# Two-layer trunk of SSD and attention mixers with gated feed-forward blocks

A Trainium2 kernel in raw Bass, and a series of changes to it. Each change is traced through the code, then its result is given.

The kernel streams the weights through a ring of four `raw` buffers, one unit at a time; ACT rounds each piece to `hi`, DVE subtracts to get `lo`, and the tensor engine forms three products per tile from the high and low parts. Inputs are transposed by the tensor engine into one of four PSUM banks, scaled by `input_gain` on DVE into one of two `hg` buffers, copied to `aT_hi` by ACT and completed to `aT_lo` by `input_lo` on DVE. `PLAN` lists the side steps of each unit, and `USES` numbers those that take a bank, which fixes the bank and the `bank_full` and `bank_read` counts. All ordering across engines comes from explicit semaphores such as `hg`, `aT_hi`, `hi_ready`, `lo_ready`, `unit_used`, `x_ssq` and `nat_normed`. The products of a column block accumulate in `acc`, whose completion `acc_done` and `unit_used` announce.

## The inputs

The reference program's inputs, by name, type and shape:

~~~text
x: float32 [1, 256, 1024]
mem: float32 [1, 256, 1024]
mix_norm_g: float32 [2, 1024]
ffn_norm_g: float32 [2, 1024]
mem_norm_g: float32 [1024]
mem_w_kv: float32 [2, 1024, 1024]
mem_q_norm_g: float32 [2, 128]
mem_k_norm_g: float32 [2, 128]
ssd_w_in: float32 [1, 1024, 4632]
ssd_conv_w: float32 [1, 4, 2560]
ssd_conv_b: float32 [1, 2560]
ssd_dt_bias: float32 [1, 24]
ssd_a_log: float32 [1, 24]
ssd_d: float32 [1, 24]
ssd_norm_g: float32 [1, 1536]
ssd_w_out: float32 [1, 2048, 1024]
sb_w_in: float32 [1, 1024, 5120]
sb_q_norm_g: float32 [1, 128]
sb_k_norm_g: float32 [1, 128]
sb_w_out: float32 [1, 2048, 1024]
ffn_w_gate_up: float32 [2, 1024, 5632]
ffn_w_down: float32 [2, 2816, 1024]
~~~

## The kernel

This version passes the check below. Parts that the changes do not touch are left out, as marked.

~~~python
from contextlib import ExitStack
import concourse.bass as bass
from concourse import mybir
P = 128
SEQ, D, MEM = 256, 1024, 256
TOK = SEQ // P
KT = D // P
MIX = 2 * D
MEM_W = MIX // 4
MEM_HEADS = 4
INNER = MIX - MEM_W
GROUPS, STATE, HP = 4, 128, 64
HEADS = INNER // HP
HPG = HEADS // GROUPS
GW = INNER // GROUPS
CONV = 4
CONV_DIM = INNER + 2 * GROUPS * STATE
SB_HEADS = INNER // P
FFN = ((-(-8 * D // 3) + 255) // 256) * 256
EPS = 1e-6
FT = CONV_DIM // P
MT = MIX // P
HT = FFN // P
SCALE = float(P) ** -0.5
RING = 4
COLS = 512
UNIT_KT = 4
QM0 = INNER + CONV_DIM
DTQ = (HEADS + MEM_W) // 2
XB = INNER
# ... lines 31 to 37 left out
FFN_BLOCKS = FFN // 256
OUT0_ROWS = [12, 0, 14, 2, 4, 6, 8, 10]
OUT1_ROWS = [12, 14, 0, 2, 4, 6, 8, 10]
DOWN_ROWS = list(range(0, HT, 2))
# ... lines 42 to 49 left out
UNITS = U_DOWN1 + len(DOWN_ROWS)
U_SEG = 17
# ... lines 52 to 59 left out
GC = [(g, c) for g in range(GROUPS) for c in range(TOK)]
HEAD_NORMS = ["qm0", "km0", "km1", "qm1", "k0", "k1", "k2", "q0", "q1", "q2"]
PLAN = {u: [] for u in range(-1, UNITS)}
def _plan():
    def at(u, *steps):
        PLAN[u] += steps
    def block_end(name):
        names = [n for n, _, _ in IN0]
        if name in names:
            return U_IN0 + 2 * names.index(name) + 1
        return U_IN1 + 2 * [n for n, _, _ in IN1].index(name) + 1
    def input_transposes(u, p):
        at(u, *[("xT", p, t, h) for t in range(TOK) for h in range(2)])
    at(-1, ("par", 0))
    input_transposes(-1, 0)
    at(1, ("par", 1))
    at(4, ("dt",))
    at(6, ("cs",))
    at(7, ("hT", "qm0", 0), ("hT", "qm0", 1), ("memnorm",))
    at(8, ("csT",))
    for i, u in enumerate((2, 8, 10, 12, 14)):
        for h in range(2):
            at(u + h, ("xb", i, h))
            if i >= 3:
                continue
            at((u if i else 6) + h + 1, ("silu", i, h))
        if i == 0:
            at(7, ("memT", 0, 0), ("memT", 0, 1))
        elif i == 1:
            at(9, ("memT", 1, 0), ("memT", 1, 1))
        elif i == 2:
            at(11, ("Bn",))
        elif i == 3:
            at(12, ("G", 0), ("G", 1))
        if i >= 3:
            at(u + 1, ("xsn", i - 3, 0), ("xsn", i - 3, 1), ("silu", i, 0))
            if i == 3:
                at(u + 2, ("silu", i, 1))
    at(16, ("silu", 4, 1))
    at(17, ("xsn", 2, 0), ("xsn", 2, 1))
    at(17, ("hT", "km0", 0), ("hT", "km0", 1))
    for i in range(len(GC) + 2):
        if 1 <= i <= len(GC):
# ... lines 103 to 107 left out
    def memory_attention(l, u_scores, u_p, u_o):
        for u, (hp, t) in zip(u_scores, [(0, 0), (0, 1), (1, 0), (1, 1)]):
            at(u, ("sc", l, hp, t))
            at(u + 1, ("pn", l, hp, t))
        for hp in range(2):
            at(u_p[2 * hp], ("pT", l, 2 * hp))
            at(u_p[2 * hp + 1], ("pT", l, 2 * hp + 1))
            at(u_o[hp], ("mo", l, hp))
        for steps in PLAN.values():
            if ("mo", l, 0) in steps and ("pT", l, 2) in steps:
                assert steps.index(("mo", l, 0)) < steps.index(("pT", l, 2))
# ... lines 119 to 125 left out
    for l, u in ((0, U_FFN0), (1, U_FFN1)):
        for j in range(FFN_BLOCKS):
            at(u + 2 * j + 2, ("ffnT", l, j))
    input_transposes(U_IN1 - 1, 2)
    u = block_end("v0") + 1
    pairs = SB_HEADS // 2
    for i in range(pairs + 1):
        if i < pairs:
            at(u + 2 * i, ("z", 2 * i), ("z", 2 * i + 1))
            at(u + 2 * i + 1, ("zd", 2 * i), ("zd", 2 * i + 1))
        if i > 0:
            b = 2 * i - 1
            at(u + 2 * i, ("sps", b), ("C", b - 1), ("C", b))
            at(u + 2 * i + 1, ("O", b - 1), ("O", b))
    for n in ("qm1", "k0", "k1", "k2", "q0", "q1", "q2"):
        at(block_end(n) + 2, ("hT", n, 0), ("hT", n, 1))
    k = block_end("qm1") + 4
    memory_attention(1, (k, k + 2, k + 2, k + 4), (k + 5, k + 5, k + 8, k + 8), (k + 6, k + 12))
    for n in HEAD_NORMS:
        at(block_end("dtq1" if n == "qm0" else n) + 1, ("hn", n))
    input_transposes(U_FFN1 - 1, 3)
_plan()
NO_BANK = ("gate", "silu", "seg", "segm", "pn", "dt", "memnorm", "sps", "zd", "hn")
EARLY, MIDDLE = ("seg", "pn", "zd", "sps", "hn"), ("segm",)
USES = {s: i for i, s in enumerate(s for u in sorted(PLAN) for s in PLAN[u] if s[0] not in NO_BANK)}
NAT = {"B": ("xb", 0, 1), "qm0": ("hT", "qm0", 1), "C": ("xb", 1, 1), "xs0": ("xb", 2, 1),
       "xs1": ("xb", 3, 1), "xs2": ("xb", 4, 1), "km0": ("hT", "km0", 1), "km1": ("hT", "km1", 1)}
NAT.update({n: ("hT", n, 1) for n in ("qm1", "k0", "k1", "k2", "q0", "q1", "q2")})
NAT_ORDER = list(NAT)
assert HEAD_NORMS == [n for n in NAT_ORDER if n[0] in "kq"]
CONV_TILES = [12, 16, 0, 4, 8]
def trunk(nc, x, mem, mix_norm_g, ffn_norm_g, mem_norm_g, mem_w_kv, mem_q_norm_g, mem_k_norm_g,
          ssd_w_in, ssd_conv_w, ssd_conv_b, ssd_dt_bias, ssd_a_log, ssd_d, ssd_norm_g, ssd_w_out,
          sb_w_in, sb_q_norm_g, sb_k_norm_g, sb_w_out, ffn_w_gate_up, ffn_w_down, out):
    F, R, I32 = mybir.dt.float32, mybir.dt.float32r, mybir.dt.int32
    ACT, ALU, AX = mybir.ActivationFunctionType, mybir.AluOpType, mybir.AxisListType
    ctx = ExitStack()
    with ctx:
        def sb(name, shape, dt=F):
            return ctx.enter_context(nc.sbuf_tensor(name, shape, dt))
        def under(specs):
            guards = [nc.sbuf_tensor(*s) for s in specs]
            made = [g.__enter__() for g in guards]
            for g in reversed(guards):
                g.__exit__(None, None, None)
            return made
        UW = UNIT_KT * COLS
# ... lines 173 to 188 left out
        ROWS_A, ROWS_B = 80 + 20 + 8, 16 + 12 + 6
# ... lines 190 to 195 left out
        def cols(n):
            taken[0] += n
            return small[:, taken[0] - n:taken[0]]
# ... lines 199 to 236 left out
        def qmT(l, h):
            return qmT0[:, h:h + 2, :] if l == 0 else hg[h // 2].rearrange("p (a b) t -> p a (b t)", a=2)
        acc = [[ctx.enter_context(nc.psum_tensor(f"acc{i}{j}", [P, COLS], F)) for j in range(2)]
               for i in range(2)]
        bank = [ctx.enter_context(nc.psum_tensor(f"bank{i}", [P, COLS], F)) for i in range(4)]
        cs_rows = nc.dram_tensor("cs_rows", (TOK * GROUPS, HPG * P), F, kind="Internal").ap()
        sems = {}
        def S(name):
            if name not in sems:
                sems[name] = ctx.enter_context(nc.semaphore(name))
            return sems[name]
# ... lines 248 to 252 left out
        bank_read = [S(f"bank_read{i}") for i in range(4)]
        def col_unit(w, c0, width, half):
            rows = w[half * UNIT_KT * P:(half + 1) * UNIT_KT * P, c0:c0 + width]
            return rows.rearrange("(t p) n -> p t n", p=P)
        def gate_up_unit(l, j, half):
            return [col_unit(ffn_w_gate_up[l], g * FFN + j * 256, 256, half) for g in range(2)]
        def row_unit(w, kt):
            return w[kt * P:(kt + 2) * P, :].rearrange("(t p) n -> p t n", p=P)
        SRC = []
# ... lines 262 to 271 left out
        LANDED = []
        for u, (src, _) in enumerate(SRC):
            LANDED.append((LANDED[u - RING] if u >= RING else 0) + 16 * (2 if isinstance(src, list) else 1))
        PIECES = [2 if u < 2 else 1 for u in range(UNITS)]
        def split_count(u, piece):
            return sum(PIECES[:u]) + piece + 1
        def piece_cols(u, piece):
            n = SRC[u][1] // PIECES[u]
            return slice(piece * n, (piece + 1) * n)
        def wait_landed(eng, u, piece):
            if piece == 0:
                eng.wait_ge(raw_landed[u % RING], LANDED[u])
            else:
                eng.wait_ge(S(f"raw_rest{u}"), 16)
        ENDS = {}
# ... lines 287 to 300 left out
        def wait_acc(eng, u, j, rows_j=None):
            kind, a = ENDS[u][:2]
            if j == (3 if kind == "rows" else 1):
                eng.wait_ge(unit_used, u + 1)
            else:
                eng.wait_ge(acc_done, done_before[a] + j + 1)
        ROWS_AT = [A_OUT0, A_DOWN0, A_OUT1, A_DOWN1]
        MODE = {}
# ... lines 309 to 317 left out
        def wait_acc_read(eng, a, j):
            eng.wait_ge(acc_free[a % 2], col_free[a] - TOK + j + 1)
        def T(step):
            return bank[USES[step] % 4]
        def wait_full(eng, step):
            eng.wait_ge(bank_full[USES[step] % 4], USES[step] // 4 + 1)
        def wait_read(eng, step):
            eng.wait_ge(bank_read[USES[step] % 4], USES[step] // 4 + 1)
        def filled(step, ins):
            ins.then_inc(bank_full[USES[step] % 4], 1)
        def read(step, ins):
            ins.then_inc(bank_read[USES[step] % 4], 1)
        BLOCK_ACC = {n: A_IN0 + i for i, (n, _, _) in enumerate(IN0)}
        BLOCK_ACC.update({n: A_IN1 + i for i, (n, _, _) in enumerate(IN1)})
        def natb(name):
            return nat[NAT_ORDER.index(name) % 2]
        def each(ap, n):
            return ap.unsqueeze(2).broadcast_to([P, ap.shape[1], n])
        def whole(ap, k):
            return ap.unsqueeze(1).broadcast_to([P, k, ap.shape[1]])
        def heads_of(c, g, n=HPG, first=0):
            at = c * HEADS + g * HPG + first
            return slice(at, at + n)
        def conv_w(j, ft):
            return vcol[:, j * FT + ft:j * FT + ft + 1]
        def conv_b(ft):
            return vcol[:, 80 + ft:81 + ft]
        MIX_G = ROWS_A + ROWS_B
        XT_GAIN = [MIX_G, ROWS_A, MIX_G + KT, ROWS_A + KT, 100]
        NORM_G = ROWS_A + 16
        MQ, MK, SQ_, SK_ = ROWS_A + 28, ROWS_A + 30, ROWS_A + 32, ROWS_A + 33
        def xt_index(step):
            if step[0] == "memT":
                return 4 + 2 * step[1] + step[2]
            _, p, t, h = step
            return (0 if p == 0 else 4 + 4 * p) + 2 * t + h
        def weights(h):
            c = slice(0, SEQ) if h % 2 == 0 else slice(SEQ, SEQ + P)
            return lsb[:, h // 2 % 2 * 2:h // 2 % 2 * 2 + 2, c]
        SC_ORDER = [(l, hp, t) for l in range(2) for hp in range(2) for t in range(TOK)]
        block = ctx.enter_context(nc.Block())
        @block.sync
        def _(sp):
            def x_in(t):
                for h in range(2):
                    c = slice(h * COLS, (h + 1) * COLS)
                    sp.dma_start(xr[:, t, c], x[0, t * P:(t + 1) * P, c]).then_inc(S(f"x_landed{t}{h}"), 16)
            def cs_out():
                wait_read(sp, ("csT",))
                sp.dma_start(cs_rows.rearrange("k (h t) -> (k h) t", h=HPG),
                             vrow[0:TOK * HEADS, 2, :]).then_inc(S("cs_rows_written"), 16)
            def decays_in(i):
                g, c = GC[i]
                sp.wait_ge(S("cs_rows_written"), 16)
                if i >= 3:
                    wait_full(sp, ("yd", *GC[i - 3]))
                k = c * GROUPS + g
                sp.dma_start(segs[i % 3].rearrange("p h t -> p (h t)"),
                             cs_rows[k:k + 1, :].broadcast_to([P, HPG * P])).then_inc(S(f"decays_landed{i % 3}"), 16)
            def piece_in(u, piece):
                src, n = SRC[u]
                dst = raw[u][:, 0:n].rearrange("p (t n) -> p t n", t=UNIT_KT)
                kk = slice(piece * 2, piece * 2 + 2)
                sem = S(f"raw_rest{u}") if piece else raw_landed[u]
                sp.dma_start(dst[:, kk, :], src[:, kk, :]).then_inc(sem, 16)
            x_in(0)
            piece_in(0, 0)
            x_in(1)
            piece_in(0, 1)
            piece_in(1, 0)
            piece_in(1, 1)
            for u in range(2, UNITS):
                if u == RING + 3:
                    for t in range(TOK):
                        sp.dma_start(memn[:, t, :], mem[0, t * P:(t + 1) * P, :]).then_inc(S("mem_landed"), 16)
                src, n = SRC[u]
                if u >= RING:
                    sp.wait_ge(unit_used, u - RING + 1)
                srcs = src if isinstance(src, list) else [src]
                dst = raw[u % RING][:, 0:n].rearrange("p (t g n) -> p t g n", t=srcs[0].shape[1], g=len(srcs))
                for g, part in enumerate(srcs):
                    sp.dma_start(dst[:, :, g, :], part).then_inc(raw_landed[u % RING], 16)
                if u == 8 + RING:
                    cs_out()
                if U_SEG - 1 <= u - RING < U_SEG - 1 + len(GC):
                    decays_in(u - RING - U_SEG + 1)
# ... lines 404 to 451 left out
            def diag_mask(v):
                return nc.gpsimd.tensor_tensor(v, v, whole(tlt[:], 2), ALU.mult)
# ... lines 454 to 472 left out
        def _(act):
            made = [0]
            def link(ins):
                made[0] += 1
                ins.then_inc(S("act_seq"), 1)
                act.wait_ge(S("act_seq"), made[0])
            def f(out_, in_, func=ACT.Copy, **k):
                return nc.scalar.activation(out_, in_, func, **k)
            act.dma_start(vrow[0:16, 2, :], mix_norm_g.rearrange("l (f p) -> (l f) p", p=P)).then_inc(S("gain_landed"), 16)
            act.preload_act_table_set("natural_log_exp_and_others")
            split_at = [0]
            def split_piece(v, piece):
                c = piece_cols(v, piece)
                wait_landed(act, v, piece)
                f(hi[v % RING][:, c], raw[v % RING][:, c]).then_inc(hi_ready, 1)
            def split_to(u):
                while split_at[0] < min(u, UNITS):
                    for piece in range(PIECES[split_at[0]]):
                        split_piece(split_at[0], piece)
                    split_at[0] += 1
            def first_inputs():
                split_piece(0, 0)
                for h in range(2):
                    step_xT(("xT", 0, 0, h))
                split_piece(0, 1)
                for h in range(2):
                    step_xT(("xT", 0, 1, h))
                split_at[0] = 1
                split_to(3)
            ssq_sums = [0]
            def sum_squares(p, src):
                i = ssq_sums[0]
                for t in range(TOK):
                    f(sq[:], src[:, t, :], ACT.Square, accum_out=ssq_x[:, t:t + 1]).then_inc(S("x_ssq"), 1)
                    act.wait_ge(S("x_ssq"), TOK * i + t + 1)
                ssq_sums[0] += 1
            def end_block(u, a, name, width):
                rs = rstd_x[4 if name[1:2] == "m" and name[0] in "kv" else (0 if u < U_OUT0 else 2)]
                if name == "B":
                    act.wait_ge(S("rstd"), 1)
                if name == "km0":
                    act.wait_ge(S("rstd"), 2)
                if name == "qm1":
                    act.wait_ge(S("rstd"), 4)
                if name in NAT_ORDER and NAT_ORDER.index(name) >= 2:
                    wait_full(act, NAT[NAT_ORDER[NAT_ORDER.index(name) - 2]])
                for t in range(TOK):
# ... lines 520 to 538 left out
                if name in HEAD_NORMS:
# ... lines 540 to 542 left out
                    if i:
                        act.wait_ge(S("nat_normed"), i)
                    f(sq[:], natb(name)[:].rearrange("p t n -> p (t n)"), ACT.Square).then_inc(S("squares"), 1)
            def dt_scan():
                act.wait_ge(S("dt_biased"), 1)
                link(f(dta, dtv, ACT.Abs))
                link(f(dta, dta, ACT.Exp, scale=-1.0))
                f(dta, dta, ACT.Ln, bias=1.0).then_inc(S("dt_log"), 1)
                act.wait_ge(S("head_vectors_landed"), 48)
                f(alog_b, alog_b, ACT.Exp).then_inc(S("dt_log"), 1)
            def step_xT(step):
                i = xt_index(step)
                mem_ = step[0] == "memT"
                t, h = step[-2:]
                dst = (mT_hi if mem_ else aT_hi)[:, 4 * h:4 * h + 4, t * P:(t + 1) * P]
                act.wait_ge(S("hg"), i + 1)
                f(dst, hg[i % 2]).then_inc(S("aT_hi"), 1)
            def conv_first(i, h):
                step, n = ("xb", i, h), 2 * i + h
                ft = CONV_TILES[i] + 2 * h
                wait_full(act, step)
                if n == 0:
                    wait_read(act, ("par", 1))
                if n >= 2:
                    act.wait_ge(S("conv_silu"), n - 1)
                for q in range(2):
                    last = f(conv[n % 2][:, q, :], T(step)[:, q * SEQ:(q + 1) * SEQ], ACT.Identity,
                             scale=conv_w(3, ft + q), bias=conv_b(ft + q))
                last.then_inc(S("conv_first"), 1)
            def conv_silu(i, h):
                wait_read(act, ("xb", i, h))
                if i >= 3 and h == 0:
                    wait_full(act, ("xsn", i - 3, 1))
                dst = bcT[:, 4 * i + 2 * h:4 * i + 2 * h + 2, :] if i < 2 else xsT[:, 2 * h:2 * h + 2, :]
                f(dst, conv[h][:], ACT.Silu).then_inc(S("conv_silu"), 1)
            def steps(step):
                kind = step[0]
                if kind in ("xT", "memT"):
                    step_xT(step)
                elif kind == "dt":
                    dt_scan()
                elif kind == "memnorm":
                    act.wait_ge(S("mem_landed"), 32)
                    sum_squares(4, memn)
                elif kind == "cs":
                    wait_read(act, step)
                    f(dte, dte, ACT.Exp).then_inc(S("cs_exp"), 1)
                    f(ecs, cs[:, HEADS:2 * HEADS], ACT.Exp).then_inc(S("cs_exp"), 1)
                elif kind == "hT":
                    _, name, h = step
                    if name[:2] == "qm":
                        l = int(name[2])
                        dst, gain = qmT(l, 2 * h), vcol[:, MQ + l:MQ + l + 1]
# ... lines 596 to 602 left out
                    wait_full(act, step)
                    read(step, f(dst.rearrange("p h t -> p (h t)"), T(step)[:], scale=gain))
                elif kind == "xb":
                    conv_first(step[1], step[2])
                elif kind == "silu":
# ... lines 608 to 626 left out
                elif kind == "gate":
                    half = step[1]
                    if half == 0:
                        wait_acc_read(act, BLOCK_ACC["z0"], 1)
                        for t in range(TOK):
                            f(zs[:, t, 0:COLS], zs[:, t, 0:COLS], ACT.Silu).then_inc(S("z_silu"), 1)
                    for g in (2 * half, 2 * half + 1):
                        act.wait_ge(S("gated"), g + 1)
# ... lines 635 to 701 left out
            for u in range(-1, UNITS):
                if u == -1 or u in ENDS and ENDS[u][0] == "rows":
# ... lines 704 to 714 left out
                    if u == -1:
                        for t in range(TOK):
                            for h in range(2):
                                act.wait_ge(S(f"x_landed{t}{h}"), 16)
                        sum_squares(0, xr)
                    else:
# ... lines 721 to 748 left out
            for t in range(TOK):
                for h in range(2):
                    act.wait_ge(S("x_added"), 13 + 2 * t + h)
                    c = slice(h * COLS, (h + 1) * COLS)
                    act.dma_start(out[0, t * P:(t + 1) * P, c], xr[:, t, c]).then_inc(S("out_written"), 16)
            act.wait_ge(S("out_written"), 64)
        @block.vector
        def _(dve):
            made = [0]
            def link(ins):
                made[0] += 1
                ins.then_inc(S("dve_seq"), 1)
                dve.wait_ge(S("dve_seq"), made[0])
            v = nc.vector
            split_at = [0]
            def split_piece(w, piece):
                c = piece_cols(w, piece)
                dve.wait_ge(hi_ready, split_count(w, piece))
                v.tensor_tensor(lo[w % RING][:, c], raw[w % RING][:, c],
                                hi[w % RING][:, c].bitcast(F), ALU.subtract).then_inc(lo_ready, 1)
            def split_to(u):
                while split_at[0] < min(u, UNITS):
                    for piece in range(PIECES[split_at[0]]):
                        split_piece(split_at[0], piece)
                    split_at[0] += 1
# ... lines 774 to 785 left out
                last.then_inc(done, 1)
                dve.wait_ge(done, nth)
            def row_norm(p, i):
                dve.wait_ge(S("x_ssq"), TOK * i)
                rsqrt(rstd_x[p], ssq_x, 2, D, S("rstd"), i)
            def input_gain(step):
                h = step[-1]
                g0 = XT_GAIN[4 if step[0] == "memT" else step[1]] + 4 * h
                wait_full(dve, step)
                v.tensor_tensor(hg[h], T(step)[:].rearrange("p (k t) -> p k t", k=4),
                                each(vcol[:, g0:g0 + 4], P), ALU.mult).then_inc(S("hg"), 1)
            def input_lo(step):
                mem_, (t, h) = step[0] == "memT", step[-2:]
                sl = (slice(None), slice(4 * h, 4 * h + 4), slice(t * P, (t + 1) * P))
                dve.wait_ge(S("aT_hi"), xt_index(step) + 1)
                read(step, v.tensor_tensor((mT_lo if mem_ else aT_lo)[sl], hg[h],
                                           (mT_hi if mem_ else aT_hi)[sl].bitcast(F), ALU.subtract))
            def input_tile(first):
                halves = [first[:-1] + (h,) for h in range(2)]
                for step in halves:
                    input_gain(step)
                for step in halves:
                    input_lo(step)
            def first_inputs():
                input_gain(("xT", 0, 0, 0))
                input_gain(("xT", 0, 0, 1))
                split_piece(0, 0)
                input_lo(("xT", 0, 0, 0))
                wait_read(dve, ("xT", 0, 0, 0))
                input_gain(("xT", 0, 1, 0))
                split_piece(0, 1)
                input_lo(("xT", 0, 1, 0))
                input_lo(("xT", 0, 0, 1))
                wait_read(dve, ("xT", 0, 0, 1))
                input_gain(("xT", 0, 1, 1))
                input_lo(("xT", 0, 1, 1))
                split_at[0] = 1
                split_to(3)
            def steps(step):
                kind = step[0]
                if kind == "par" and step[1] == 0:
                    wait_full(dve, step)
                    read(step, v.tensor_copy(vcol[:, MIX_G:MIX_G + 16], T(step)[:, 0:16]))
                    wait_read(dve, step)
                elif kind == "par":
                    wait_full(dve, step)
                    link(v.tensor_copy(vcol[:, 0:ROWS_A], T(step)[:, 0:ROWS_A]))
                    read(step, v.tensor_copy(vcol[:, ROWS_A:ROWS_A + ROWS_B], T(step)[:, P:P + ROWS_B]))
                    wait_read(dve, step)
                    link(v.tensor_scalar(gq_scaled, vcol[:, SQ_:SQ_ + 1], SCALE, None, ALU.mult))
                elif kind == "memT" and step[2] == 0:
                    input_tile(step)
                elif kind == "memnorm":
                    row_norm(4, 2)
                elif kind == "dt":
                    dve.wait_ge(S("head_vectors_landed"), 48)
                    for t in range(TOK):
# ... lines 843 to 850 left out
                elif kind == "cs":
# ... lines 852 to 854 left out
                    dve.wait_ge(S("cs_exp"), 2)
                    v.tensor_tensor(dte, dte, dt[:, 0:HEADS], ALU.mult).then_inc(S("dtdte"), 1)
                elif kind == "xb":
                    _, i, h = step
# ... lines 859 to 909 left out
                elif kind == "gate":
                    half = step[1]
                    if half == 0:
                        dve.wait_ge(S("z_silu"), TOK)
                    wait_acc_read(dve, BLOCK_ACC[("z1", "z2")[half]], 1)
                    dve.wait_ge(S("y_whole"), 2 * half + 2)
                    for g in (2 * half, 2 * half + 1):
                        s = slice(g * GW, (g + 1) * GW)
                        v.tensor_tensor(y[:, :, s], y[:, :, s], zs[:, :, s], ALU.mult).then_inc(S("gated"), 1)
                    dve.wait_ge(S("y_ssq"), TOK * 2 * (half + 1))
                    ryh = ry[:, 4 * half:4 * half + 4]
                    rsqrt(ryh, ssqy[:, 4 * half:4 * half + 4], 4, GW, S("y_rstd"), half + 1)
# ... lines 922 to 994 left out
            def head_norm(name):
                i = HEAD_NORMS.index(name)
                dve.wait_ge(S("squares"), i + 1)
                link(v.reduce_sum(ssq8, sq[:].rearrange("p (h n) -> p h n", n=P), axis=AX.X))
                rsqrt(r8, ssq8, 8, P, S("head_rstd"), i + 1)
                b = natb(name)[:].rearrange("p t (h n) -> p (t h) n", n=P)
                v.tensor_tensor(b, b, each(r8, P), ALU.mult).then_inc(S("nat_normed"), 1)
            for u in range(-1, UNITS):
                if u == -1:
# ... lines 1004 to 1047 left out
        def _(pe):
            mm = nc.tensor.matmul
            def begin(step):
                i = USES[step]
                if i >= 4:
                    pe.wait_ge(bank_read[i % 4], i // 4)
                return bank[i % 4]
            def tr(dst, src):
                return nc.tensor.transpose(dst, src, ident[:])
            def products(ps, stat_hi, stat_lo, mov_hi, mov_lo, first, last):
                mm(ps, stat_hi, mov_lo, start=first, stop=False)
                mm(ps, stat_hi, mov_hi, start=False, stop=False)
                return mm(ps, stat_lo, mov_hi, start=False, stop=last)
            def wait_acc_free(a, j):
                b = a - 2
                if b < 0:
                    return
                if b in MODE:
                    _, i, t = MODE[b]
                    pe.wait_ge(S("x_added"), 4 * i + 2 * t + j + 1)
                else:
                    wait_acc_read(pe, b, j)
            def col_products(u, a, half, t, width, act_hi, act_lo):
                s = u % RING
                if half == 0:
                    wait_acc_free(a, t)
                per = UNIT_KT // PIECES[u]
                for k in range(UNIT_KT):
                    if k % per == 0:
                        pe.wait_ge(lo_ready, split_count(u, k // per))
                    kt = half * UNIT_KT + k
                    tt, w = slice(t * P, (t + 1) * P), slice(k * width, (k + 1) * width)
                    last = products(acc[a % 2][t][:, 0:width], act_hi[:, kt, tt], act_lo[:, kt, tt],
                                    hi[s][:, w], lo[s][:, w], kt == 0, kt == KT - 1)
                return last
            def row_products(u, a, kt0, t, first, final, act_hi, act_lo):
                s = u % RING
                pe.wait_ge(lo_ready, split_count(u, 0))
                for h in range(2):
                    if first:
                        wait_acc_free(a + t, h)
                    for k in range(2):
                        tt, w = slice(t * P, (t + 1) * P), slice(k * D + h * COLS, k * D + (h + 1) * COLS)
                        last = products(acc[(a + t) % 2][h][:], act_hi[:, kt0 + k, tt], act_lo[:, kt0 + k, tt],
                                        hi[s][:, w], lo[s][:, w], first and k == 0, final and k == 1)
                    if final and (t, h) != (1, 1):
                        last.then_inc(acc_done, 1)
                return last
            def steps(step):
                kind = step[0]
                if kind in NO_BANK:
# ... lines 1099 to 1109 left out
                elif kind == "xT":
                    _, p, t, h = step
                    if p == 0:
                        pe.wait_ge(S(f"x_landed{t}{h}"), 16)
                    else:
                        pe.wait_ge(S("x_added"), 4 * (p - 1) + 2 * t + h + 1)
# ... lines 1116 to 1129 left out
                elif kind == "hT":
                    _, name, h = step
                    pe.wait_ge(S("nat_normed"), HEAD_NORMS.index(name) + 1)
                    for q in range(2):
                        for t in range(TOK):
# ... lines 1135 to 1186 left out
                elif kind == "sc":
                    _, l, hp, t = step
                    for h in range(2):
                        wait_read(pe, ("hT", f"km{l}", h))
                        wait_read(pe, ("hT", f"qm{l}", h))
                    for h in range(2):
                        hh = 2 * hp + h
# ... lines 1194 to 1218 left out
                elif kind == "z":
                    h = step[1]
                    for n in ("k", "q"):
                        wait_read(pe, ("hT", f"{n}{h // 4}", h % 4 // 2))
                    mm(b[:, 0:SEQ], kT[:, h, 0:P], qT[:, h, :], start=True, stop=True)
                    last = mm(b[:, SEQ:SEQ + P], kT[:, h, P:SEQ], qT[:, h, P:SEQ], start=True, stop=True)
                elif kind == "C":
# ... lines 1226 to 1232 left out
                    for i, part in enumerate(sp_parts):
                        last = mm(sums_, tgt_r[:], part[:, :, c], start=(i == 0), stop=(h % 2 == 1 and i == 1))
                    if h % 2 == 0:
                        for i, part in enumerate(sp_parts):
# ... lines 1237 to 1243 left out
                    mm(b[:, 0:SEQ], vn[:, 0, h * P:(h + 1) * P], w[:, 0:SEQ], start=True, stop=False)
                    last = mm(b[:, P:SEQ], vn[:, 1, h * P:(h + 1) * P], w[:, SEQ:SEQ + P], start=False, stop=True)
                filled(step, last)
            def wait_acc_read_all(a):
                for t in range(TOK):
                    wait_acc_read(pe, a, t)
            def inputs_ready(p, t):
                for h in range(2):
                    wait_read(pe, ("memT", t, h) if p == 4 else ("xT", p, t, h))
            def column_phase(u0, a0, p, widths, memory=()):
                for i, width in enumerate(widths):
                    u, a = u0 + 2 * i, a0 + i
                    operand = (mT_hi, mT_lo) if i in memory else (aT_hi, aT_lo)
                    if p == i == 0:
                        for half in range(2):
                            for t in range(TOK):
                                wait_read(pe, ("xT", 0, t, half))
                                last = col_products(u + half, a, half, t, width, *operand)
                                if half == 1 and t == 0:
                                    last.then_inc(acc_done, 1)
                            last.then_inc(unit_used, 1)
                            for step in PLAN[u + half]:
                                steps(step)
                        continue
                    if i == 0:
                        inputs_ready(p, 0)
                        col_products(u, a, 0, 0, width, *operand)
                        for h in range(2):
                            steps(("xT", p, 1, h))
                        col_products(u + 1, a, 1, 0, width, *operand).then_inc(acc_done, 1)
                        inputs_ready(p, 1)
                        col_products(u, a, 0, 1, width, *operand).then_inc(unit_used, 1)
                        for step in PLAN[u]:
                            steps(step)
                        col_products(u + 1, a, 1, 1, width, *operand).then_inc(unit_used, 1)
                        for step in PLAN[u + 1]:
                            steps(step)
                        continue
                    if memory and i == min(memory):
                        for t in range(TOK):
                            inputs_ready(4, t)
                    for half in range(2):
                        last = col_products(u + half, a, half, 0, width, *operand)
                        if half == 1:
                            last.then_inc(acc_done, 1)
                        col_products(u + half, a, half, 1, width, *operand).then_inc(unit_used, 1)
                        for step in PLAN[u + half]:
                            steps(step)
            def row_phase(u0, a0, p, rows, needs, act_hi, act_lo):
                def part(i, t):
                    return row_products(u0 + i, a0, rows[i], t, i == 0, i == len(rows) - 1, act_hi, act_lo)
                n = len(rows)
                for i in range(n - 2):
                    for step in needs(rows[i]):
                        wait_read(pe, step)
                    part(i, 0)
                    part(i, 1).then_inc(unit_used, 1)
                    for step in PLAN[u0 + i]:
                        steps(step)
                for i in (n - 2, n - 1):
                    for step in needs(rows[i]):
                        wait_read(pe, step)
                    part(i, 0)
                part(n - 2, 1).then_inc(unit_used, 1)
                for h in range(2 if p else 0):
                    steps(("xT", p, 0, h))
                part(n - 1, 1).then_inc(unit_used, 1)
            def keep_warm(n):
                for _ in range(n):
                    mm(acc[1][0][:, 0:P], ones[:], ones[:], start=True, stop=True)
            pe.wait_ge(S("ones_made"), 1)
            keep_warm(7)
            for step in PLAN[-1]:
                steps(step)
                if step == ("xT", 0, 0, 1):
                    keep_warm(4)
            keep_warm(2)
            column_phase(U_IN0, A_IN0, 0, [b[2] for b in IN0], [i for i, b in enumerate(IN0) if b[0][1:2] == "m"])
            row_phase(U_OUT0, A_OUT0, 1, OUT0_ROWS,
                      lambda kt: [("mo", 0, (kt - 12) // 2)] if kt >= 12 else [("yT", kt // 2)], oT_hi0, oT_lo0)
            column_phase(U_FFN0, A_FFN0, 1, [COLS] * FFN_BLOCKS)
            row_phase(U_DOWN0, A_DOWN0, 2, DOWN_ROWS, lambda kt: [("ffnT", 0, kt // 2)], uT_hi, uT_lo)
            column_phase(U_IN1, A_IN1, 2, [b[2] for b in IN1])
            row_phase(U_OUT1, A_OUT1, 3, OUT1_ROWS,
                      lambda kt: [("mo", 1, (kt - 12) // 2)] if kt >= 12 else [("O", kt), ("O", kt + 1)],
                      oT_hi1, oT_lo1)
            column_phase(U_FFN1, A_FFN1, 3, [COLS] * FFN_BLOCKS)
            row_phase(U_DOWN1, A_DOWN1, None, DOWN_ROWS, lambda kt: [("ffnT", 1, kt // 2)], uT_hi, uT_lo)
_INS = ["x", "mem", "mix_norm_g", "ffn_norm_g", "mem_norm_g", "mem_w_kv", "mem_q_norm_g", "mem_k_norm_g",
        "ssd_w_in", "ssd_conv_w", "ssd_conv_b", "ssd_dt_bias", "ssd_a_log", "ssd_d", "ssd_norm_g", "ssd_w_out",
        "sb_w_in", "sb_q_norm_g", "sb_k_norm_g", "sb_w_out", "ffn_w_gate_up", "ffn_w_down"]
def kernel(**inputs):
# ... lines 1336 to 1340 left out
    for name in _INS:
        a = np.ascontiguousarray(inputs[name])
        arrays[f"in_{name}"] = a
        args.append(nc.dram_tensor(f"in_{name}", a.shape, mybir.dt.from_np(a.dtype), kind="ExternalInput").ap())
    out = nc.dram_tensor("out", (1, SEQ, D), mybir.dt.float32, kind="ExternalOutput").ap()
# ... lines 1346 to 1348 left out
~~~

## The check

Each version is built for the chip and then run in the instruction-level simulator with its race detector on. The run must end, and the outputs must be finite and agree with the reference within bounds. A version can fail by a data race (a PSUM bank conflict among them), a semaphore race, a deadlock, NaN or inf, wrong values, a read of memory that it has not written, or a refusal by the build. The simulator fills memory that was never written with NaN and refuses most reads of bytes that still belong to an earlier tile.

## Change 1, to the kernel above

~~~diff
--- before.py
+++ after.py
@@ -358,10 +358,9 @@
         block = ctx.enter_context(nc.Block())
         @block.sync
         def _(sp):
-            def x_in(t):
-                for h in range(2):
-                    c = slice(h * COLS, (h + 1) * COLS)
-                    sp.dma_start(xr[:, t, c], x[0, t * P:(t + 1) * P, c]).then_inc(S(f"x_landed{t}{h}"), 16)
+            def x_in(t, h):
+                c = slice(h * COLS, (h + 1) * COLS)
+                sp.dma_start(xr[:, t, c], x[0, t * P:(t + 1) * P, c]).then_inc(S(f"x_landed{t}{h}"), 16)
             def cs_out():
                 wait_read(sp, ("csT",))
                 sp.dma_start(cs_rows.rearrange("k (h t) -> (k h) t", h=HPG),
@@ -380,12 +379,10 @@
                 kk = slice(piece * 2, piece * 2 + 2)
                 sem = S(f"raw_rest{u}") if piece else raw_landed[u]
                 sp.dma_start(dst[:, kk, :], src[:, kk, :]).then_inc(sem, 16)
-            x_in(0)
-            piece_in(0, 0)
-            x_in(1)
-            piece_in(0, 1)
-            piece_in(1, 0)
-            piece_in(1, 1)
+            for half in range(2):
+                for t in range(TOK):
+                    x_in(t, half)
+                    piece_in(half, t)
             for u in range(2, UNITS):
                 if u == RING + 3:
                     for t in range(TOK):
@@ -492,13 +489,15 @@
                     split_at[0] += 1
             def first_inputs():
                 split_piece(0, 0)
-                for h in range(2):
-                    step_xT(("xT", 0, 0, h))
+                step_xT(("xT", 0, 0, 0))
                 split_piece(0, 1)
-                for h in range(2):
-                    step_xT(("xT", 0, 1, h))
-                split_at[0] = 1
-                split_to(3)
+                split_piece(1, 0)
+                step_xT(("xT", 0, 1, 0))
+                step_xT(("xT", 0, 0, 1))
+                split_piece(1, 1)
+                step_xT(("xT", 0, 1, 1))
+                split_at[0] = 2
+                split_to(4)
             ssq_sums = [0]
             def sum_squares(p, src):
                 i = ssq_sums[0]
~~~

The change loads `x` in half-row blocks alternating with the pieces of units 0 and 1, and reorders the scalar engine's `first_inputs` to take half 0 of both tiles before half 1. Two things are to be checked: whether `input_gain` overwrites each `hg` buffer only after `step_xT` and `input_lo` have read it, and whether each `hi_ready` count reached matches the piece that `split_count` names.

DVE calls `input_gain` for tile 0 half 0, tile 0 half 1, tile 1 half 0 and tile 1 half 1, writing `hg[h]` and raising `hg` to 1 through 4. ACT now copies indices 0, 2, 1, 3, raising `aT_hi` to 1 through 4. The third gain overwrites `hg[0]` after DVE has passed `aT_hi >= 1` and `wait_read(dve, ("xT", 0, 0, 0))`; neither depends on ACT's wait for `hg >= 3`. `input_lo(("xT", 0, 1, 0))` waits for 3, which covers indices 2 and 1. `input_lo(("xT", 0, 0, 1))` asks only for 2 although its copy comes third, but it stands behind the wait for 3, and the Trainium skill's PSUM page makes VectorE's queue strict FIFO. `wait_read` then guards the last write to `hg[1]`.

ACT splits pieces (0,0), (0,1), (1,0), (1,1), then units 2 and 3, so `hi_ready` reaches 1 through 6. With `PIECES` 2, 2, 1, 1, `split_count` names exactly 1, 2, 3, 4, 5, 6. Each loaded piece keeps its own `raw_landed` or `raw_rest` semaphore.

Verdict: it passes the check.

Result: the version passed the check.

## Change 2, on top of change 1

~~~diff
--- before.py
+++ after.py
@@ -71,15 +71,17 @@
     def input_transposes(u, p):
         at(u, *[("xT", p, t, h) for t in range(TOK) for h in range(2)])
     at(-1, ("par", 0))
-    input_transposes(-1, 0)
+    at(-1, *[("xT", 0, t, h) for h in range(2) for t in range(TOK)])
     at(1, ("par", 1))
     at(4, ("dt",))
     at(6, ("cs",))
-    at(7, ("hT", "qm0", 0), ("hT", "qm0", 1), ("memnorm",))
+    at(7, ("hT", "qm0", 0), ("hT", "qm0", 1))
+    at(8, ("memsq",))
+    at(12, ("memnorm",))
     at(8, ("csT",))
     for i, u in enumerate((2, 8, 10, 12, 14)):
         for h in range(2):
-            at(u + h, ("xb", i, h))
+            at(u + (h if i else 3 * h), ("xb", i, h))
             if i >= 3:
                 continue
             at((u if i else 6) + h + 1, ("silu", i, h))
@@ -145,7 +147,7 @@
         at(block_end("dtq1" if n == "qm0" else n) + 1, ("hn", n))
     input_transposes(U_FFN1 - 1, 3)
 _plan()
-NO_BANK = ("gate", "silu", "seg", "segm", "pn", "dt", "memnorm", "sps", "zd", "hn")
+NO_BANK = ("gate", "silu", "seg", "segm", "pn", "dt", "memsq", "memnorm", "sps", "zd", "hn")
 EARLY, MIDDLE = ("seg", "pn", "zd", "sps", "hn"), ("segm",)
 USES = {s: i for i, s in enumerate(s for u in sorted(PLAN) for s in PLAN[u] if s[0] not in NO_BANK)}
 NAT = {"B": ("xb", 0, 1), "qm0": ("hT", "qm0", 1), "C": ("xb", 1, 1), "xs0": ("xb", 2, 1),
@@ -350,7 +352,7 @@
             if step[0] == "memT":
                 return 4 + 2 * step[1] + step[2]
             _, p, t, h = step
-            return (0 if p == 0 else 4 + 4 * p) + 2 * t + h
+            return 2 * h + t if p == 0 else 4 + 4 * p + 2 * t + h
         def weights(h):
             c = slice(0, SEQ) if h % 2 == 0 else slice(SEQ, SEQ + P)
             return lsb[:, h // 2 % 2 * 2:h // 2 % 2 * 2 + 2, c]
@@ -580,8 +582,9 @@
                     step_xT(step)
                 elif kind == "dt":
                     dt_scan()
-                elif kind == "memnorm":
+                elif kind == "memsq":
                     act.wait_ge(S("mem_landed"), 32)
+                    act.wait_ge(S("nat_normed"), 1)
                     sum_squares(4, memn)
                 elif kind == "cs":
                     wait_read(act, step)
@@ -791,13 +794,13 @@
                 h = step[-1]
                 g0 = XT_GAIN[4 if step[0] == "memT" else step[1]] + 4 * h
                 wait_full(dve, step)
-                v.tensor_tensor(hg[h], T(step)[:].rearrange("p (k t) -> p k t", k=4),
+                v.tensor_tensor(hg[xt_index(step) % 2], T(step)[:].rearrange("p (k t) -> p k t", k=4),
                                 each(vcol[:, g0:g0 + 4], P), ALU.mult).then_inc(S("hg"), 1)
             def input_lo(step):
                 mem_, (t, h) = step[0] == "memT", step[-2:]
                 sl = (slice(None), slice(4 * h, 4 * h + 4), slice(t * P, (t + 1) * P))
                 dve.wait_ge(S("aT_hi"), xt_index(step) + 1)
-                read(step, v.tensor_tensor((mT_lo if mem_ else aT_lo)[sl], hg[h],
+                read(step, v.tensor_tensor((mT_lo if mem_ else aT_lo)[sl], hg[xt_index(step) % 2],
                                            (mT_hi if mem_ else aT_hi)[sl].bitcast(F), ALU.subtract))
             def input_tile(first):
                 halves = [first[:-1] + (h,) for h in range(2)]
@@ -807,19 +810,21 @@
                     input_lo(step)
             def first_inputs():
                 input_gain(("xT", 0, 0, 0))
-                input_gain(("xT", 0, 0, 1))
                 split_piece(0, 0)
                 input_lo(("xT", 0, 0, 0))
+                split_piece(0, 1)
+                input_gain(("xT", 0, 1, 0))
                 wait_read(dve, ("xT", 0, 0, 0))
-                input_gain(("xT", 0, 1, 0))
-                split_piece(0, 1)
+                input_gain(("xT", 0, 0, 1))
                 input_lo(("xT", 0, 1, 0))
+                wait_read(dve, ("xT", 0, 1, 0))
+                input_gain(("xT", 0, 1, 1))
+                split_piece(1, 0)
                 input_lo(("xT", 0, 0, 1))
-                wait_read(dve, ("xT", 0, 0, 1))
-                input_gain(("xT", 0, 1, 1))
+                split_piece(1, 1)
                 input_lo(("xT", 0, 1, 1))
-                split_at[0] = 1
-                split_to(3)
+                split_at[0] = 2
+                split_to(4)
             def steps(step):
                 kind = step[0]
                 if kind == "par" and step[1] == 0:
@@ -1066,12 +1071,12 @@
                     pe.wait_ge(S("x_added"), 4 * i + 2 * t + j + 1)
                 else:
                     wait_acc_read(pe, b, j)
-            def col_products(u, a, half, t, width, act_hi, act_lo):
+            def col_products(u, a, half, t, width, act_hi, act_lo, ks=range(UNIT_KT)):
                 s = u % RING
-                if half == 0:
+                if half == 0 and ks[0] == 0:
                     wait_acc_free(a, t)
                 per = UNIT_KT // PIECES[u]
-                for k in range(UNIT_KT):
+                for k in ks:
                     if k % per == 0:
                         pe.wait_ge(lo_ready, split_count(u, k // per))
                     kt = half * UNIT_KT + k
@@ -1249,6 +1254,22 @@
             def inputs_ready(p, t):
                 for h in range(2):
                     wait_read(pe, ("memT", t, h) if p == 4 else ("xT", p, t, h))
+            def first_block(u, a, width, act_hi, act_lo):
+                wait_read(pe, ("xT", 0, 0, 0))
+                col_products(u, a, 0, 0, width, act_hi, act_lo, (0, 1))
+                steps(("xT", 0, 0, 1))
+                col_products(u, a, 0, 0, width, act_hi, act_lo, (2, 3))
+                steps(("xT", 0, 1, 1))
+                wait_read(pe, ("xT", 0, 1, 0))
+                col_products(u, a, 0, 1, width, act_hi, act_lo).then_inc(unit_used, 1)
+                for step in PLAN[u]:
+                    steps(step)
+                wait_read(pe, ("xT", 0, 0, 1))
+                col_products(u + 1, a, 1, 0, width, act_hi, act_lo).then_inc(acc_done, 1)
+                wait_read(pe, ("xT", 0, 1, 1))
+                col_products(u + 1, a, 1, 1, width, act_hi, act_lo).then_inc(unit_used, 1)
+                for step in PLAN[u + 1]:
+                    steps(step)
             def column_phase(u0, a0, p, widths, memory=()):
                 for i, width in enumerate(widths):
                     u, a = u0 + 2 * i, a0 + i
~~~

The change orders the first transposes by half, indexes `hg` by `xt_index`, splits `memsq` from `memnorm`, moves a conv step and defines `first_block`. Two things are to be checked: whether the `hg` and `aT_hi` counts follow one order in both `first_inputs`, and whether `memsq` writes `sq` and `ssq_x` only after their earlier readers finish, without a circular wait on `nat_normed`.

For phase 0 `xt_index` is `2 * h + t`: tile 0 half 0, tile 1 half 0, tile 0 half 1, tile 1 half 1 get 0 to 3 and `hg` buffers 0, 1, 0, 1. Gains, copies and `input_lo` calls all follow that order, so `hg` and `aT_hi` each count 1 to 4 for the step that waits. `hg[0]` is rewritten after `aT_hi >= 1` and `wait_read` of the first step, `hg[1]` after `aT_hi >= 2` and `wait_read` of the second. ACT raises `hi_ready` to 3 before it waits for `hg >= 2`; DVE needs only 2 before that gain. In other phases the parity is still `h`.

`sq` is read by `reduce_sum` in `head_norm("qm0")`, linked before the instruction that raises `nat_normed` to 1. The earlier reader of `ssq_x` raises `rstd` to 1, which ACT awaits at block `"B"`. `("hT", "qm0", 0)` at unit 7 already depends on `nat_normed >= 1`, so `memsq` at unit 8 adds no circle. DVE asks for `x_ssq >= 4` only at unit 12.

Verdict: it passes the check.

Result: the version passed the check.

## Change 3, on top of change 1

~~~diff
--- before.py
+++ after.py
@@ -145,7 +145,7 @@
         at(block_end("dtq1" if n == "qm0" else n) + 1, ("hn", n))
     input_transposes(U_FFN1 - 1, 3)
 _plan()
-NO_BANK = ("gate", "silu", "seg", "segm", "pn", "dt", "memnorm", "sps", "zd", "hn")
+NO_BANK = ("gate", "silu", "seg", "segm", "pn", "dt", "memsq", "memnorm", "sps", "zd", "hn")
 EARLY, MIDDLE = ("seg", "pn", "zd", "sps", "hn"), ("segm",)
 USES = {s: i for i, s in enumerate(s for u in sorted(PLAN) for s in PLAN[u] if s[0] not in NO_BANK)}
 NAT = {"B": ("xb", 0, 1), "qm0": ("hT", "qm0", 1), "C": ("xb", 1, 1), "xs0": ("xb", 2, 1),
@@ -350,7 +350,7 @@
             if step[0] == "memT":
                 return 4 + 2 * step[1] + step[2]
             _, p, t, h = step
-            return (0 if p == 0 else 4 + 4 * p) + 2 * t + h
+            return 2 * h + t if p == 0 else 4 + 4 * p + 2 * t + h
         def weights(h):
             c = slice(0, SEQ) if h % 2 == 0 else slice(SEQ, SEQ + P)
             return lsb[:, h // 2 % 2 * 2:h // 2 % 2 * 2 + 2, c]
~~~

The change adds `memsq` to `NO_BANK` and makes `xt_index` number the first phase's input tiles by half and then by tile. Two things are to be checked: whether `step_xT` reads through `hg[i % 2]` the buffer that `input_gain` wrote as `hg[h]` for that step, and whether the `hg` and `aT_hi` counts derived from `xt_index` match the order in which the steps run.

`input_gain` and `input_lo` use `hg[h]`, while `step_xT` uses `hg[i % 2]`. With `2 * h + t` that remainder is `t`. For tile 1 half 0, `i` is 1, so ACT reads `hg[1]`, which holds tile 0 half 1; for tile 0 half 1 it reads `hg[0]`. These two copies are exchanged, but each is behind a completed write, so this fault alone would show only in the final values.

DVE's gains run tile 0 half 0, tile 0 half 1, tile 1 half 0, so the gain for `("xT", 0, 1, 0)` writes `hg[0]` as count 3. Its `input_lo` waits for `aT_hi >= 2`. ACT makes that second increment having waited for `hg` no further than 2, the gain of `("xT", 0, 0, 1)`. No semaphore connects the third gain to the `input_lo` that reads `hg[0]`; `split_piece(0, 1)` between them waits only on `hi_ready`. That is a race, met before any output is compared. By the Trainium skill's VectorE page one intervening op hides such a stale read on silicon, but the exchanged copies would be wrong there too.

Verdict: it fails with a data race.

Result: the version failed with a data race.

~~~text
RaceCondition: Single-core race (core 0)
READ(hg) without proper synchronization with prior op WRITE(hg) which is DVE instruction #6, but this READ is only synchronized with DVE instructions through #5.
Prior Instruction I-1567 : DVE TensorTensor wait:S[bank_full3]>=1 out=[dt.float32@hg_set:[[1024, 128], [1, 512]]] in=[dt.float32@bank3_set:[[512, 128], [1, 512]], dt.float32@vcol_set+142:[[158, 128], [1, 4], [0, 128]]] op=AluOpType.mult  update:S[hg]++1
Current Instruction I-1571 : DVE TensorTensor wait:S[aT_hi]>=2 out=[dt.float32r@aT_lo_set+128:[[2048, 128], [256, 4], [1, 128]]] in=[dt.float32@hg_set:[[1024, 128], [1, 512]], dt.float32@aT_hi_set+128:[[2048, 128], [256, 4], [1, 128]]] op=AluOpType.subtract  update:S[bank_read3]++1
~~~

## Change 4, on top of change 2

~~~diff
--- before.py
+++ after.py
@@ -360,9 +360,10 @@
         block = ctx.enter_context(nc.Block())
         @block.sync
         def _(sp):
-            def x_in(t, h):
-                c = slice(h * COLS, (h + 1) * COLS)
-                sp.dma_start(xr[:, t, c], x[0, t * P:(t + 1) * P, c]).then_inc(S(f"x_landed{t}{h}"), 16)
+            def x_in(t):
+                for h in range(2):
+                    c = slice(h * COLS, (h + 1) * COLS)
+                    sp.dma_start(xr[:, t, c], x[0, t * P:(t + 1) * P, c]).then_inc(S(f"x_landed{t}{h}"), 16)
             def cs_out():
                 wait_read(sp, ("csT",))
                 sp.dma_start(cs_rows.rearrange("k (h t) -> (k h) t", h=HPG),
@@ -381,10 +382,12 @@
                 kk = slice(piece * 2, piece * 2 + 2)
                 sem = S(f"raw_rest{u}") if piece else raw_landed[u]
                 sp.dma_start(dst[:, kk, :], src[:, kk, :]).then_inc(sem, 16)
-            for half in range(2):
-                for t in range(TOK):
-                    x_in(t, half)
-                    piece_in(half, t)
+            x_in(0)
+            piece_in(0, 0)
+            x_in(1)
+            piece_in(0, 1)
+            piece_in(1, 0)
+            piece_in(1, 1)
             for u in range(2, UNITS):
                 if u == RING + 3:
                     for t in range(TOK):
@@ -1275,15 +1278,7 @@
                     u, a = u0 + 2 * i, a0 + i
                     operand = (mT_hi, mT_lo) if i in memory else (aT_hi, aT_lo)
                     if p == i == 0:
-                        for half in range(2):
-                            for t in range(TOK):
-                                wait_read(pe, ("xT", 0, t, half))
-                                last = col_products(u + half, a, half, t, width, *operand)
-                                if half == 1 and t == 0:
-                                    last.then_inc(acc_done, 1)
-                            last.then_inc(unit_used, 1)
-                            for step in PLAN[u + half]:
-                                steps(step)
+                        first_block(u, a, width, *operand)
                         continue
                     if i == 0:
                         inputs_ready(p, 0)
@@ -1333,11 +1328,11 @@
                     mm(acc[1][0][:, 0:P], ones[:], ones[:], start=True, stop=True)
             pe.wait_ge(S("ones_made"), 1)
             keep_warm(7)
-            for step in PLAN[-1]:
-                steps(step)
-                if step == ("xT", 0, 0, 1):
-                    keep_warm(4)
-            keep_warm(2)
+            steps(("par", 0))
+            steps(("xT", 0, 0, 0))
+            keep_warm(6)
+            steps(("xT", 0, 1, 0))
+            keep_warm(4)
             column_phase(U_IN0, A_IN0, 0, [b[2] for b in IN0], [i for i, b in enumerate(IN0) if b[0][1:2] == "m"])
             row_phase(U_OUT0, A_OUT0, 1, OUT0_ROWS,
                       lambda kt: [("mo", 0, (kt - 12) // 2)] if kt >= 12 else [("yT", kt // 2)], oT_hi0, oT_lo0)
~~~

The change makes the sync queue load both halves of each `x` tile together, runs the first column block through `first_block`, and issues the first transposes explicitly. Two things are to be checked: whether the new load order still supplies each `x_landed`, `raw_landed` and `raw_rest` wait with its own data, and whether `first_block` and both `first_inputs` can each proceed without waiting on one another in a cycle.

`x_in(t)` issues two loads, one per half, each with its own `S(f"x_landed{t}{h}")`. The four pieces use `raw_landed[0]`, `raw_rest0`, `raw_landed[1]` and `raw_rest1`. That is eight transfers on eight semaphores, each raised by 16 and awaited at 16, since `LANDED[0]` and `LANDED[1]` are 16. Any order of issue or completion therefore leaves each wait tied to its own data. The sync queue waits on nothing before unit 4, where it asks for `unit_used >= 1`.

In `first_block` the tensor engine first needs `input_lo` of `("xT", 0, 0, 0)` and `lo_ready >= 1`. DVE supplies them from a transpose already issued plus ACT's `hi_ready` 1 and `aT_hi` 1. `lo_ready` 2 then needs nothing further but `hi_ready` 2. DVE's gains 2, 3 and 4 need the other transposes; the second is issued before the block, the third after `lo_ready >= 1`, the fourth after `lo_ready >= 2`. ACT's waits for `hg` 2, 3 and 4 follow its splits up to (1,0), and (1,1) follows the third copy, which DVE awaits only after the fourth gain. Each engine can proceed.

Verdict: it passes the check.

Result: the version passed the check.

## Change 5, on top of change 2

~~~diff
--- before.py
+++ after.py
@@ -71,7 +71,7 @@
     def input_transposes(u, p):
         at(u, *[("xT", p, t, h) for t in range(TOK) for h in range(2)])
     at(-1, ("par", 0))
-    at(-1, *[("xT", 0, t, h) for h in range(2) for t in range(TOK)])
+    input_transposes(-1, 0)
     at(1, ("par", 1))
     at(4, ("dt",))
     at(6, ("cs",))
@@ -1275,15 +1275,7 @@
                     u, a = u0 + 2 * i, a0 + i
                     operand = (mT_hi, mT_lo) if i in memory else (aT_hi, aT_lo)
                     if p == i == 0:
-                        for half in range(2):
-                            for t in range(TOK):
-                                wait_read(pe, ("xT", 0, t, half))
-                                last = col_products(u + half, a, half, t, width, *operand)
-                                if half == 1 and t == 0:
-                                    last.then_inc(acc_done, 1)
-                            last.then_inc(unit_used, 1)
-                            for step in PLAN[u + half]:
-                                steps(step)
+                        first_block(u, a, width, *operand)
                         continue
                     if i == 0:
                         inputs_ready(p, 0)
@@ -1333,11 +1325,11 @@
                     mm(acc[1][0][:, 0:P], ones[:], ones[:], start=True, stop=True)
             pe.wait_ge(S("ones_made"), 1)
             keep_warm(7)
-            for step in PLAN[-1]:
-                steps(step)
-                if step == ("xT", 0, 0, 1):
-                    keep_warm(4)
-            keep_warm(2)
+            steps(("par", 0))
+            steps(("xT", 0, 0, 0))
+            keep_warm(6)
+            steps(("xT", 0, 1, 0))
+            keep_warm(4)
             column_phase(U_IN0, A_IN0, 0, [b[2] for b in IN0], [i for i, b in enumerate(IN0) if b[0][1:2] == "m"])
             row_phase(U_OUT0, A_OUT0, 1, OUT0_ROWS,
                       lambda kt: [("mo", 0, (kt - 12) // 2)] if kt >= 12 else [("yT", kt // 2)], oT_hi0, oT_lo0)
~~~

The change lists the first transposes in `PLAN[-1]` tile by tile, runs the first column block through `first_block`, and issues the early transposes explicitly. Two things are to be checked: whether the banks and counts that `USES` assigns hold for the order in which the tensor engine issues the `xT` steps, and whether the waits in `first_block` and both `first_inputs` form no cycle.

`USES` gives `("par", 0)` 0, then tile 0 half 0 the number 1, tile 0 half 1 the number 2, tile 1 half 0 the number 3 and tile 1 half 1 the number 4: banks 0, 1, 2, 3, 0. The tensor engine issues tile 1 half 0 before tile 0 half 1, so bank 3 fills before bank 2. Both are first uses, for which `begin` waits on nothing, and `wait_full` and `wait_read` ask each bank separately for count 1. Of these five only number 4 reuses a bank: it waits for `bank_read[0]` 1, from `("par", 0)`, and is itself awaited at 2. It is the last of the four, so those counts hold.

`xt_index` does not depend on `PLAN`; gains, copies and `input_lo` still run with indices 0 to 3. `first_block` needs the first `input_lo` and `lo_ready` 1 before its third transpose, and `lo_ready` 2 before its fourth. DVE raises these before the gains that read those transposes. The second `input_lo` precedes DVE's fourth gain, and the half-1 waits come after all four transposes, so no circle closes.

Verdict: it passes the check.

Result: the version passed the check.
